# Two-layer trunk with SwiGLU, convolution mixers, windowed attention and cross-attention

A Trainium2 kernel in raw Bass, and a series of changes to it. Each change is traced through the code, then its result is given.

The kernel is written per engine: SP streams weight blocks into a ring, ScalarE and VectorE split fp32 values into high and low float32r parts, and TensorE adds three products of those parts per block. Each layer runs a SwiGLU block, a mixer, cross-attention over a memory and a second SwiGLU block. In the first layer's mixer, a 31-tap causal convolution over four chunks of `aT` is shared between GpSimd (chunk 0, with `hid` as a two-slot product buffer) and VectorE (chunks 1 to 3, issued in slices by a Python generator `taps`). TensorE then takes the mean over all four chunks of `conv` with a matmul against `ones`. Everything is ordered by hand-counted semaphores: `conv_step` counts VectorE's convolution steps, `pool_conv` GpSimd's accumulations, `tap_product` its products, and `mm_done`, `mm_read_dve` and `mm_read_act` the PSUM banks.

## The inputs

The reference program's inputs, by name, type and shape:

~~~text
x: float32 [1, 256, 1024]
mem: float32 [1, 256, 1024]
ffn1_norm: float32 [2, 1024]
ffn1_w_gu: float32 [2, 1024, 5632]
ffn1_w_down: float32 [2, 2816, 1024]
mix_norm: float32 [2, 1024]
even_w_in: float32 [1, 1024, 1792]
conv_a_w: float32 [1, 31, 512]
conv_a_b: float32 [1, 512]
conv_a_ln_g: float32 [1, 512]
conv_a_ln_b: float32 [1, 512]
swa_sinks: float32 [1, 8]
even_w_out: float32 [1, 1024, 1024]
odd_w_in: float32 [1, 1024, 3072]
sc_conv_w: float32 [1, 3, 1024]
odd_w_out: float32 [1, 1024, 1024]
xa_norm: float32 [2, 1024]
xa_mem_norm: float32 [2, 1024]
xa_wq: float32 [2, 1024, 1024]
xa_wkv: float32 [2, 1024, 2048]
xa_wo: float32 [2, 1024, 1024]
ffn2_norm: float32 [2, 1024]
ffn2_w_gu: float32 [2, 1024, 5632]
ffn2_w_down: float32 [2, 2816, 1024]
final_norm: float32 [1024]
~~~

## The kernel

This version passes the check below. Parts that the changes do not touch are left out, as marked.

~~~python
from collections import defaultdict
from contextlib import ExitStack
import concourse.bass as bass
from concourse import mybir
F32 = mybir.dt.float32
F32R = mybir.dt.float32r
I32 = mybir.dt.int32
ALU = mybir.AluOpType
ACT = mybir.ActivationFunctionType
AX = mybir.AxisListType
P = 128
D = 1024
KD = D // P
HALF = 512
TOK = 256
FF = 2816
FG = 256
GROUPS = FF // FG
CH = 512
TAPS = 31
SC_TAPS = 3
QH, KVH, HD = 8, 2, 64
XH, XHD = 4, 256
MEM = 256
RMS_EPS = 1e-6
LN_EPS = 1e-5
FAR = 1e30
RAW = 6
RING = 12
BLK = 1024
LANDED = 32
TURN_STEPS = 2
TURN_FROM, TURNS = 3, 4
QUERY_SPLITS = (1, 1, 1, 2, 1, 2, 1, 2)
TOTAL_BLOCKS = 4 * (GROUPS * 6) + 2 * 16 + (15 + KD) + (3 * KD + KD) + 2 * (KD + KD)
PER_TURN = {
    "blk": 6 * TURN_STEPS, "blk_used": 5 * TURN_STEPS, "mm": 2 * TURN_STEPS, "mm_read_dve": 2 * TURN_STEPS, "silu": 2 * TURN_STEPS,
    "tr": 2 * TURN_STEPS, "tr_hi": 2 * TURN_STEPS, "tr_read_dve": 2 * TURN_STEPS,
}
class Tally:
    def __init__(self):
        self.n = defaultdict(int)
        self.turn = None
    def at(self, name, back=0):
        v = self.n[name] - back
        return v if self.turn is None else v + self.turn * PER_TURN[name]
    def add(self, name, k=1):
        self.n[name] += k
    def leave_loop(self, turns=TURNS):
        self.turn = None
        for name, k in PER_TURN.items():
            self.n[name] += k * (turns - 1)
def trunk(nc, x, mem, ffn1_norm, ffn1_w_gu, ffn1_w_down, mix_norm, even_w_in, conv_a_w, conv_a_b, conv_a_ln_g,
          conv_a_ln_b, swa_sinks, even_w_out, odd_w_in, sc_conv_w, odd_w_out, xa_norm, xa_mem_norm, xa_wq, xa_wkv,
          xa_wo, ffn2_norm, ffn2_w_gu, ffn2_w_down, final_norm, out):
    ctx = ExitStack()
    with ctx:
        def sb(name, shape, dt=F32):
            return ctx.enter_context(nc.sbuf_tensor(name, shape, dt))
        def ps(name, shape):
            return ctx.enter_context(nc.psum_tensor(name, shape, F32))
        def sem(name):
            return ctx.enter_context(nc.semaphore(name))
# ... lines 64 to 70 left out
        mem_lo = sb("mem_lo", [P, KD, MEM], F32R)
        hid = sb("hid", [P, 2, FG])
        hidT_hi = sb("hidT_hi", [P, 2, FG // P, P], F32R)
        hidT_lo = sb("hidT_lo", [P, 2, FG // P, P], F32R)
# ... lines 75 to 77 left out
        val = sb("val", [P, MEM // P, D])
        prmT = sb("prmT", [P, CH // P, 40])
        ident = sb("ident", [P, P])
        ones = sb("ones", [P, P])
# ... lines 82 to 107 left out
        dist_int = view(3584, 2 * P)
        aT = view(0, CH // P, TAPS - 1 + TOK)
        conv = view(1144, CH // P, TOK)
        swa_qT = view(2168, QH // 2, TOK)
        swa_kT = view(3192, KVH, TOK)
# ... lines 113 to 121 left out
        ln_out = view(1144, CH // P, TOK)
        conv_part = xn[:, 0, HALF:HALF + TOK]
        pT = view(0, KD, SC_TAPS - 1 + TOK)
        gate_c = view(2064, TOK)
# ... lines 126 to 161 left out
        step = sem("step")
        conv_step = sem("conv_step")
        top_ready = sem("top_ready")
        exp_done = sem("exp_done")
        probs_ready = sem("probs_ready")
        out_hi = sem("out_hi")
        tap_product = sem("tap_product")
        pool_conv = sem("pool_conv")
        scaled = sem("scaled")
        ln_dve = sem("ln_dve")
# ... lines 172 to 178 left out
        def _(sp):
            c = Tally()
            def load(*parts):
# ... lines 182 to 185 left out
                for i, src in enumerate(parts):
                    inner = src.shape[2] if len(src.shape) == 3 else BLK
                    dst = w_raw[:, slot, :].rearrange("p (a b) -> p a b", b=inner * len(parts))
                    dst = dst[:, :, i * inner:(i + 1) * inner]
# ... lines 190 to 193 left out
            def gate_up(w, g):
                v = w.rearrange("(k p) (u f) -> p k u f", p=P, u=2)
                for kk in range(KD // 2):
                    load(*(v[:, 2 * kk:2 * kk + 2, u, bass.ds(g * FG, FG)] for u in range(2)))
            def rows(w, first, n):
                for k in range(n):
                    load(w[bass.ds((first + k) * P, P), :])
            def columns(w, first):
                load(w.rearrange("(k p) n -> p k n", p=P)[:, :, first:first + P])
            def values(w, g):
                v = w.rearrange("(k p) n -> p k n", p=P)
                for kk in range(KD // 2):
                    load(v[:, 2 * kk:2 * kk + 2, D + g * HALF:D + (g + 1) * HALF])
            def load_gain(row):
                if c.n["norms"]:
                    sp.wait_ge(xn_ready, c.n["xn"])
                sp.dma_start(gain[:, :], row.partition_broadcast(P)).then_inc(gain_landed, 16)
                c.add("norms")
            def swiglu(w_gu, w_down, next_gain, start=False):
# ... lines 213 to 215 left out
                for g in range(1, TURN_FROM):
                    gate_up(w_gu, g)
                    rows(w_down, (g - 1) * 2, 2)
                    if start and g == 1:
                        load_small()
                with sp.Fori(0, TURNS) as turn:
# ... lines 222 to 227 left out
                load_gain(next_gain)
                rows(w_down, 2 * (GROUPS - 1), 2)
            def load_small():
                sp.wait_ge(prm_zero, 1)
                sp.dma_start(prm[0:TAPS, :], conv_a_w[0]).then_inc(prm_landed, 16)
                sp.dma_start(prm[31:32, :], conv_a_b[0:1, :]).then_inc(prm_landed, 16)
                sp.dma_start(prm[32:33, :], conv_a_ln_g[0:1, :]).then_inc(prm_landed, 16)
# ... lines 235 to 242 left out
            def load_x(t):
                sp.dma_start(h[:, t, :], x[0, t * P:(t + 1) * P, :]).then_inc(x_landed[t], 16)
            load_x(0)
            load_gain(ffn1_norm[0, :])
            for layer in range(2):
# ... lines 248 to 253 left out
                if layer == 0:
# ... lines 255 to 270 left out
                    rows(even_w_out[0], 0, 4)
                else:
                    w = odd_w_in[0]
                    for n in range(KD):
# ... lines 275 to 288 left out
                rows(xa_wo[layer], 0, KD)
                swiglu(ffn2_w_gu[layer], ffn2_w_down[layer], ffn1_norm[1, :] if layer == 0 else final_norm[:])
            for t in range(2):
                for half in range(2):
# ... lines 293 to 296 left out
            sp.wait_ge(stored, 64)
        @block.gpsimd
        def _(pool):
            c = Tally()
            def made(ins):
                ins.then_inc(const_step, 1)
                c.add("const")
                pool.wait_ge(const_step, c.n["const"])
            made(nc.gpsimd.memset(half_neg[:, :], -0.5))
            made(nc.gpsimd.memset(ident[:, :], 0.0))
            nc.gpsimd.affine_select(out=ident[:, :], in_=ident[:, :], compare_op=ALU.not_equal, fill=1.0, base=0,
                                    pattern=[[-1, P]], channel_multiplier=1).then_inc(const_ready, 1)
            nc.gpsimd.memset(ones[:, :], 1.0 / CH).then_inc(const_ready, 1)
            nc.gpsimd.iota(dist_int.bitcast(I32), pattern=[[-1, 2 * P]], base=P,
                           channel_multiplier=1).then_inc(const_ready, 1)
            def power(k):
                for _ in range(k):
                    t = c.n["norm"] % 2
                    c.add("norm")
                    pool.wait_ge(ms_ready, c.n["norm"])
                    nc.gpsimd.tensor_tensor(rstd[:, t:t + 1], ms[:, t:t + 1], half_neg[:, :],
                                            ALU.pow).then_inc(rstd_ready, 1)
            power(1)
            pool.wait_ge(dist_ready, 1)
            made(nc.gpsimd.affine_select(out=dist[:, :], in_=dist[:, :], compare_op=ALU.is_ge, fill=FAR, base=P,
                                         pattern=[[-1, 2 * P]], channel_multiplier=1))
            nc.gpsimd.affine_select(out=dist[:, :], in_=dist[:, :], compare_op=ALU.is_ge, fill=FAR, base=-1,
                                    pattern=[[1, 2 * P]], channel_multiplier=-1).then_inc(const_ready, 1)
            power(1)
            power(2)
            power(2)
            pool.wait_ge(mm_read_dve, 2 * GROUPS + 1)
            def tap_of(k):
                nc.gpsimd.tensor_scalar(hid[:, k % 2, :], aT[:, 0, k:k + TOK], prmT[:, 0, k:k + 1], None,
                                        ALU.mult).then_inc(tap_product, 1)
            nc.gpsimd.tensor_scalar(conv[:, 0, :], aT[:, 0, 0:TOK], prmT[:, 0, 0:1], prmT[:, 0, 31:32], ALU.mult,
                                    ALU.add).then_inc(pool_conv, 1)
            tap_of(1)
            for k in range(1, TAPS):
                pool.wait_ge(pool_conv, k)
                if k + 1 < TAPS:
                    tap_of(k + 1)
                pool.wait_ge(tap_product, k)
                nc.gpsimd.tensor_tensor(conv[:, 0, :], conv[:, 0, :], hid[:, k % 2, :],
                                        ALU.add).then_inc(pool_conv, 1)
            pool.wait_ge(ln_dve, 1)
            nc.gpsimd.tensor_tensor(rs, var, half_neg[:, :].broadcast_to([P, 2]), ALU.pow).then_inc(ln_pool, 1)
            power(2 * 8)
        @block.scalar
        def _(act):
            c = Tally()
            xn_read = [0, 0]
            def split(k, behind=None):
                for _ in range(k):
                    n = c.n["blk"]
                    if n >= TOTAL_BLOCKS:
                        return
                    if behind == "used":
                        c.add("blk_used")
                        act.wait_ge(blk_used, c.at("blk_used"))
                    if behind == "mm":
                        act.wait_ge(mm_done, c.at("mm"))
                    if behind == "acc":
                        act.wait_ge(acc_done, c.n["acc"])
                    landed = LANDED * (n // RAW + 1)
                    if c.turn is not None:
                        landed = landed + c.turn * (LANDED * PER_TURN["blk"] // RAW)
                    act.wait_ge(raw_landed[n % RAW], landed)
                    c.add("blk")
                    nc.scalar.activation(w_hi[:, n % RING, :], w_raw[:, n % RAW, :], ACT.Copy).then_inc(blk_hi, 1)
            def load_table(function):
                act.wait_ge(const_ready, 1)
                nc.scalar.activation(warm[:, :], half_neg[:, :], function)
            def next_mm():
                bank = mm_bank[c.n["mm"] % 2]
                c.add("mm")
                act.wait_ge(mm_done, c.at("mm"))
                return bank
            def next_tr():
                bank = tr_bank[c.n["tr"] % 2]
                c.add("tr")
                act.wait_ge(tr_done, c.at("tr"))
                return bank
            def skip_mm(k=1):
                c.add("mm", k)
                c.add("mm_read_dve", k)
            def silu(t):
                bank = next_mm()
                c.add("mm_read_dve")
                nc.scalar.activation(hid[:, t, :], bank[:, 0:FG], ACT.Silu).then_inc(silu_done, 1)
            def hi_hid(t):
                bank = next_tr()
                c.add("tr_hi")
                nc.scalar.activation(hidT_hi[:, t, :, :], bank[:, 0:FG].rearrange("p (a b) -> p a b", b=P),
                                     ACT.Copy).then_inc(tr_hi, 1)
            def hi_rows(t, dst, chunks=(0, 4)):
                for k in chunks:
                    bank = next_tr()
                    xn_read[t] = c.n["tr"]
                    c.add("tr_hi")
                    nc.scalar.activation(dst[:, k:k + 4, t * P:(t + 1) * P],
                                         bank[:, :].rearrange("p (a b) -> p a b", b=P), ACT.Copy).then_inc(tr_hi, 1)
# ... lines 399 to 408 left out
            def copy_mm(dst, cols=HALF):
                bank = next_mm()
                nc.scalar.activation(dst, bank[:, 0:cols], ACT.Copy).then_inc(mm_read_act, 1)
            def copy_tr(dst):
                bank = next_tr()
                nc.scalar.activation(dst, bank[:, :], ACT.Copy).then_inc(tr_read_act, 1)
            def swiglu(with_mem, start, last):
# ... lines 416 to 452 left out
                one_step(with_mem)
                turns = TURNS - 1 if last else TURNS
                with act.Fori(0, turns) as turn:
                    c.turn = turn
                    for _ in range(TURN_STEPS):
                        one_step()
                    c.leave_loop(turns)
                if last:
                    for _ in range(TURN_STEPS):
# ... lines 462 to 475 left out
            def out_rows(turn_inside=False):
# ... lines 477 to 483 left out
                split(1, "acc")
            def key_copies(k0, k1):
                for k in range(k0, k1):
                    copy_mm(keyT[:, k, :], MEM)
                    split(1, "mm")
            def value_copies(g):
                for m in range(2):
                    copy_mm(val[:, m, g * HALF:(g + 1) * HALF])
                split(4, "mm")
            def mixer_head():
                squares_of(1, h, True)
                key_copies(0, 3)
                hi_rows(1, act_hi)
                key_copies(3, 4)
            def even_mixer():
# ... lines 499 to 552 left out
                def y_part(n):
                    act.wait_ge(ln_act, 2 + n)
                    nc.scalar.activation(act_hi[:, n, :], ln_out[:, n, :], ACT.Copy).then_inc(y_hi, 1)
                for n in range(CH // P):
                    act.wait_ge(scaled, n + 1)
                    nc.scalar.activation(ln_out[:, n, :], centred[:, n, :], ACT.Silu, bias=prmT[:, n, 33:34],
                                         scale=prmT[:, n, 32:33]).then_inc(ln_act, 1)
                    y_part(n)
                split(3, "used")
# ... lines 562 to 602 left out
                def hi_out(hd):
                    bank = next_mm()
                    c.add("mm_read_dve")
                    nc.scalar.activation(mem_hi[:, 2 * hd:2 * hd + 2, :],
                                         bank[:, :].rearrange("p (a b) -> p a b", b=TOK), ACT.Copy).then_inc(out_hi, 1)
                def copy_probs(hd):
                    bank = next_tr()
                    nc.scalar.activation(xa_pT[:, hd, :, :], bank[:, :].rearrange("p (a b) -> p a b", b=TOK),
                                         ACT.Copy).then_inc(tr_read_act, 1)
                def queries(n):
                    copy_mm(xa_qT[:, n, :], TOK)
                    split(QUERY_SPLITS[n], "mm")
# ... lines 615 to 646 left out
        def _(dve):
# ... lines 648 to 657 left out
            def chained(ins):
                ins.then_inc(step, 1)
                c.add("step")
                dve.wait_ge(step, c.n["step"])
            def next_mm():
                bank = mm_bank[c.n["mm"] % 2]
                c.add("mm")
                dve.wait_ge(mm_done, c.at("mm"))
                return bank
            def next_tr():
                bank = tr_bank[c.n["tr"] % 2]
                c.add("tr")
                c.add("tr_hi")
                dve.wait_ge(tr_hi, c.at("tr_hi"))
                return bank
            def skip_mm(k=1):
                c.add("mm", k)
                c.add("mm_read_act", k)
            def gated(t):
# ... lines 677 to 680 left out
                c.add("mm_read_dve")
                nc.vector.tensor_tensor(hid[:, t, :], hid[:, t, :], bank[:, FG:2 * FG],
                                        ALU.mult).then_inc(mm_read_dve, 1)
            def lo_hid(t):
                bank = next_tr()
                nc.vector.tensor_tensor(hidT_lo[:, t, :, :], bank[:, 0:FG].rearrange("p (a b) -> p a b", b=P),
                                        hidT_hi[:, t, :, :].bitcast(F32), ALU.subtract).then_inc(tr_read_dve, 1)
                c.add("tr_read_dve")
            def lo_rows(t, dst, hi, chunks=(0, 4)):
                for k in chunks:
                    bank = next_tr()
                    part = slice(t * P, (t + 1) * P)
                    nc.vector.tensor_tensor(dst[:, k:k + 4, part], bank[:, :].rearrange("p (a b) -> p a b", b=P),
                                            hi[:, k:k + 4, part].bitcast(F32),
                                            ALU.subtract).then_inc(tr_read_dve, 1)
                    c.add("tr_read_dve")
            def residual(t, scale):
                c.add("acc")
                dve.wait_ge(acc_done, c.n["acc"])
                for half in range(2):
                    cols = slice(half * HALF, (half + 1) * HALF)
                    nc.vector.scalar_tensor_tensor(out=h[:, t, cols], in0=acc[t][:, cols], scalar=scale,
                                                   in1=h[:, t, cols], op0=ALU.mult,
                                                   op1=ALU.add).then_inc(h_ready, 1)
                c.add("h", 2)
            def mean_square(t, eps=RMS_EPS):
                c.add("ssq", 2)
                dve.wait_ge(ssq_ready, c.n["ssq"])
                nc.vector.tensor_scalar(ms[:, t:t + 1], ssq[:, t, 0:1], ssq[:, t, 1:2], eps, ALU.add,
                                        ALU.add).then_inc(ms_ready, 1)
            def normed(t, src, g, wait_gain=False):
# ... lines 712 to 716 left out
                for half in range(2):
                    cols = slice(half * HALF, (half + 1) * HALF)
                    nc.vector.scalar_tensor_tensor(out=xn[:, t, cols], in0=src[:, t, cols], scalar=rstd[:, t:t + 1],
                                                   in1=g[:, cols], op0=ALU.mult, op1=ALU.mult).then_inc(xn_ready, 1)
                c.add("xn", 2)
            def swiglu(scale_before, with_mem, start, last):
# ... lines 723 to 739 left out
                if start:
# ... lines 741 to 743 left out
                    c.add("tr_read_dve")
                    nc.vector.tensor_copy(prmT[:, :, :], bank[:, :].rearrange("p (a b) -> p a b", b=P)[:, :, 0:40]
                                          ).then_inc(tr_read_dve, 1)
                lo_hid(0)
# ... lines 748 to 765 left out
                one_step(with_mem)
                turns = TURNS - 1 if last else TURNS
                with dve.Fori(0, turns) as turn:
                    c.turn = turn
                    for _ in range(TURN_STEPS):
                        one_step()
                    c.leave_loop(turns)
                if last:
                    for _ in range(TURN_STEPS):
# ... lines 775 to 782 left out
                gated(1)
                split(1)
                lo_hid(1)
                split(2)
                if not last:
                    lo_rows(0, act_lo, act_hi)
                split(2)
            def out_rows(turn_inside=False):
                residual(0, 1.0)
                mean_square(0)
                normed(0, h, gain, True)
                split(4)
                if turn_inside:
                    lo_rows(0, act_lo, act_hi)
                split(4)
            def mixer_head():
                residual(1, 0.5)
                mean_square(1)
                normed(1, h, gain)
                skip_mm(3)
                split(3)
                lo_rows(1, act_lo, act_hi)
                skip_mm()
                split(1)
            def even_mixer():
                mixer_head()
                nc.vector.memset(aT[:, :, 0:TAPS - 1], 0.0).then_inc(pad_zero, 1)
                dve.wait_ge(pad_zero, 1)
                tokens = []
                def taps():
                    lead = (TAPS + 1) // 2
                    turns = [(n, conv[:, n, :], k) for k in range(TAPS) for n in (1, 2)]
                    turns += [(3, to, k + at) for k in range(lead)
                              for to, at in ((conv[:, 3, :], 0), (conv_part, lead)) if k + at < TAPS]
                    for n, to, k in turns:
                        c.add("conv")
                        taken = aT[:, n, k:k + TOK]
                        if k == 0:
                            dve.wait_ge(mm_read_dve, tokens[n])
                            nc.vector.tensor_scalar(to, taken, prmT[:, n, 0:1], prmT[:, n, 31:32], ALU.mult,
                                                    ALU.add).then_inc(conv_step, 1)
                        elif n == 3 and k == lead:
                            nc.vector.tensor_scalar(to, taken, prmT[:, n, k:k + 1], None,
                                                    ALU.mult).then_inc(conv_step, 1)
                        else:
                            dve.wait_ge(conv_step, c.n["conv"] - 2)
                            nc.vector.scalar_tensor_tensor(out=to, in0=taken, scalar=prmT[:, n, k:k + 1], in1=to,
                                                           op0=ALU.mult, op1=ALU.add).then_inc(conv_step, 1)
                        yield
                    dve.wait_ge(conv_step, c.n["conv"])
                    c.add("conv")
                    nc.vector.tensor_tensor(conv[:, 3, :], conv[:, 3, :], conv_part, ALU.add).then_inc(conv_step, 1)
                conv_taps = taps()
                def tap(k):
                    for _ in range(k):
                        next(conv_taps, None)
                for n in range(CH // P):
                    skip_mm()
                    split(1)
                    bank = next_mm()
                    dve.wait_ge(mm_read_act, c.n["mm_read_act"])
                    c.add("mm_read_dve")
                    nc.vector.tensor_tensor(aT[:, n, TAPS - 1:TAPS - 1 + TOK], sig, bank[:, 0:TOK],
                                            ALU.mult).then_inc(mm_read_dve, 1)
                    tokens.append(c.n["mm_read_dve"])
                    split(1)
                    if n >= 2:
                        tap(5)
                for n in range(QH // 2 + KVH + 1):
                    skip_mm()
                    split(1)
                    tap(4 if n < QH // 2 + KVH else 2)
                skip_mm()
                slopes = [2.0 ** (-8.0 * (hd + 1) / QH) for hd in range(QH)]
                def scores(t, first, count, width):
                    bank = next_mm()
                    c.add("mm_read_dve")
                    away = dist[:, 2 * P - width:2 * P]
                    for i in range(count):
                        hd = first + 2 * i
                        ins = nc.vector.scalar_tensor_tensor(
                            out=swa_p[t][:, hd * width:(hd + 1) * width], in0=away, scalar=-slopes[hd] * HD ** 0.5,
                            in1=bank[:, i * width:(i + 1) * width], op0=ALU.mult, op1=ALU.add)
                    ins.then_inc(mm_read_dve, 1)
                    dve.wait_ge(mm_read_dve, c.n["mm_read_dve"])
# ... lines 868 to 870 left out
                def maxima(t):
                    chained(nc.vector.scalar_tensor_tensor(out=neg[:, t, :], in0=top[:, t, :], scalar=HD ** -0.5,
                                                           in1=sink[:, :], op0=ALU.mult, op1=ALU.max))
                    chained(nc.vector.tensor_tensor(top[:, t, :], sink[:, :], neg[:, t, :], ALU.subtract))
                    nc.vector.tensor_scalar(neg[:, t, :], neg[:, t, :], -1.0, None, ALU.mult).then_inc(top_ready, 1)
                def sums(t):
                    c.add("exp", QH + 1)
                    dve.wait_ge(exp_done, c.n["exp"])
                    chained(nc.vector.tensor_tensor(den[:, t, :], den[:, t, :], esink[:, t, :], ALU.add))
                    chained(nc.vector.reciprocal(rinv[:, t, :], den[:, t, :]))
                def heads_out(t):
                    bank = next_mm()
                    c.add("mm_read_dve")
                    nc.vector.tensor_tensor(xn[:, t, 0:HALF].rearrange("p (a b) -> p a b", b=HD),
                                            bank[:, :].rearrange("p (a b) -> p a b", b=HD),
                                            rinv[:, t, :].unsqueeze(2).broadcast_to([P, QH, HD]),
                                            ALU.mult).then_inc(mm_read_dve, 1)
                skip_mm()
                for odd in range(2):
                    scores(0, odd, 4, P)
                maxima(0)
                split(1)
                tap(1)
                skip_mm()
                for j in range(2):
                    scores(1, j, 2, 2 * P)
                split(1)
                tap(6)
                sums(0)
                skip_mm()
                scores(1, 4, 2, 2 * P)
                heads_out(0)
                scores(1, 5, 2, 2 * P)
                maxima(1)
                split(1)
                tap(12)
                skip_mm()
                split(1)
                c.add("tr", 2)
                lo_rows(0, act_lo, act_hi, (4,))
                tap(14)
                skip_mm()
                c.add("tr", 4)
                sums(1)
                skip_mm()
                tap(14)
                heads_out(1)
                tap(6)
                lo_rows(1, act_lo, act_hi, (4,))
                tap(CH // P * TAPS)
                bank = next_mm()
                c.add("mm_read_dve")
                over_chunks = [P, CH // P, TOK]
                nc.vector.tensor_tensor(centred, conv, bank[:, 0:TOK].unsqueeze(1).broadcast_to(over_chunks),
                                        ALU.subtract).then_inc(mm_read_dve, 1)
                split(2)
                bank = next_mm()
                nc.vector.tensor_scalar(var, bank[:, 0:2], LN_EPS, None, ALU.add).then_inc(ln_dve, 1)
                dve.wait_ge(ln_pool, 1)
                for t in range(2):
                    nc.vector.tensor_scalar(diag[:, t, :], ident[:, :], rs[:, t:t + 1], float(CH), ALU.mult,
                                            ALU.mult).then_inc(ln_dve, 1)
                split(2)
                bank = next_mm()
                for n in range(CH // P):
                    nc.vector.tensor_tensor(centred[:, n, :], centred[:, n, :], bank[:, 0:TOK],
                                            ALU.mult).then_inc(scaled, 1)
                for n in range(CH // P):
                    dve.wait_ge(y_hi, n + 1)
                    nc.vector.tensor_tensor(act_lo[:, n, :], ln_out[:, n, :], act_hi[:, n, :].bitcast(F32),
                                            ALU.subtract).then_inc(y_ready, 1)
                split(4)
                residual(0, 1.0)
                mean_square(0)
                normed(0, h, gain, True)
                split(4)
            def odd_mixer():
                mixer_head()
                nc.vector.memset(pT[:, :, 0:SC_TAPS - 1], 0.0).then_inc(pad_zero, 1)
                dve.wait_ge(pad_zero, 2)
                for n in range(KD):
# ... lines 952 to 956 left out
                    nc.vector.tensor_tensor(pT[:, n, SC_TAPS - 1:SC_TAPS - 1 + TOK], gate_c, bank[:, 0:TOK],
                                            ALU.mult).then_inc(mm_read_dve, 1)
                    dve.wait_ge(mm_read_dve, c.n["mm_read_dve"])
                    w = prmT[:, n % 4, 34 + 3 * (n // 4):37 + 3 * (n // 4)]
                    chained(nc.vector.tensor_scalar(sc_acc, pT[:, n, 0:TOK], w[:, 0:1], None, ALU.mult))
                    split(1)
                    for k in range(1, SC_TAPS):
                        chained(nc.vector.scalar_tensor_tensor(out=sc_acc, in0=pT[:, n, k:k + TOK],
                                                               scalar=w[:, k:k + 1], in1=sc_acc, op0=ALU.mult,
                                                               op1=ALU.add))
                    bank = next_mm()
                    c.add("mm_read_dve")
                    nc.vector.tensor_tensor(sc_y[:, n, :], sc_acc, bank[:, 0:TOK], ALU.mult).then_inc(mm_read_dve, 1)
                    split(1)
                dve.wait_ge(mm_read_dve, c.n["mm_read_dve"])
# ... lines 972 to 982 left out
            def cross_attention():
# ... lines 984 to 991 left out
                def maxima(hd):
                    bank = next_mm()
                    s = bank[:, :].rearrange("p (a b) -> p a b", b=MEM)
                    chained(nc.vector.tensor_reduce(top[:, :, hd], s, AX.X, ALU.max))
                    nc.vector.tensor_scalar(neg[:, :, hd], top[:, :, hd], -(XHD ** -0.5), None,
                                            ALU.mult).then_inc(top_ready, 1)
                def probs(hd):
                    c.add("exp", 2)
                    dve.wait_ge(exp_done, c.n["exp"])
                    chained(nc.vector.reciprocal(rinv[:, :, hd], den[:, :, hd]))
                    nc.vector.tensor_tensor(xa_p[:, hd, :, :], xa_p[:, hd, :, :],
                                            rinv[:, :, hd].unsqueeze(2).broadcast_to([P, 2, MEM]),
                                            ALU.mult).then_inc(probs_ready, 1)
                def lo_out(hd):
                    bank = next_mm()
# ... lines 1007 to 1012 left out
                def queries(n):
                    skip_mm()
                    split(QUERY_SPLITS[n])
# ... lines 1016 to 1035 left out
            split(3)
            swiglu(None, True, True, False)
            even_mixer()
            cross_attention()
# ... lines 1040 to 1048 left out
        def _(pe):
            c = Tally()
            mm_free = [None, None]
            tr_free = [None, None]
            def start_mm():
                if c.turn is not None:
                    pe.wait_ge(mm_read_dve, c.at("mm_read_dve", 1))
                elif mm_free[0]:
                    pe.wait_ge(*mm_free[0])
                return mm_bank[c.n["mm"] % 2]
            def end_mm(ins, reader):
                ins.then_inc(mm_done, 1)
                c.add("mm")
                if isinstance(reader, tuple):
                    freed = reader
                elif reader == "dve":
                    c.add("mm_read_dve")
                    freed = (mm_read_dve, c.n["mm_read_dve"])
                else:
                    c.add("mm_read_act")
                    freed = (mm_read_act, c.n["mm_read_act"])
                mm_free[0], mm_free[1] = mm_free[1], freed
            def start_tr():
                if c.turn is not None:
                    pe.wait_ge(tr_read_dve, c.at("tr_read_dve", 1))
                elif tr_free[0]:
                    pe.wait_ge(*tr_free[0])
                return tr_bank[c.n["tr"] % 2]
            def end_tr(ins, reader="dve"):
                ins.then_inc(tr_done, 1)
                c.add("tr")
                name, s = ("tr_read_dve", tr_read_dve) if reader == "dve" else ("tr_read_act", tr_read_act)
                c.add(name)
                tr_free[0], tr_free[1] = tr_free[1], (s, c.n[name])
            def take(n):
                value = n + 1
                if c.turn is not None:
                    value = value + c.turn * PER_TURN["blk"]
                pe.wait_ge(blk_ready, value)
            def products(out_ap, stat, mov, first, last):
                pairs = ((stat[0], mov[0]), (stat[0], mov[1]), (stat[1], mov[0]))
                for i, (a, b) in enumerate(pairs):
                    ins = nc.tensor.matmul(out_ap, a, b, start=first and i == 0, stop=last and i == 2)
                return ins
            def tile_of(pair, k, t):
                return tuple(a[:, k, t * P:(t + 1) * P] for a in pair)
# ... lines 1095 to 1109 left out
            def gu(t, n):
                gate_up(t, n, t == 1)
            def turn_hid(t, job):
                bank = start_tr()
                pe.wait_ge(mm_read_dve, c.at("mm_read_dve", job))
                for i in range(FG // P):
                    ins = nc.tensor.transpose(bank[:, i * P:(i + 1) * P], hid[:, t, i * P:(i + 1) * P], ident[:, :])
                end_tr(ins)
# ... lines 1118 to 1133 left out
            def acc_free(t):
                if c.n["sums"]:
                    pe.wait_ge(h_ready, 4 * (c.n["sums"] - 1) + 2 * (t + 1))
# ... lines 1137 to 1145 left out
            def swiglu(with_mem, start, last):
# ... lines 1147 to 1189 left out
                if not last:
                    turn_rows(0)
                down(1, m, 0 if last else 2, last=True)
                c.n["blk"] = m + 2
                c.add("sums")
            def chunk(pair, reader):
# ... lines 1196 to 1204 left out
                c.add("blk")
            def values(before_end=None):
                n = c.n["blk"]
                for m in range(2):
                    bank = start_mm()
                    for kk in range(4):
                        take(n + kk)
                        if m == 1 and kk == 3 and before_end:
                            before_end()
                        for j in range(2):
# ... lines 1215 to 1223 left out
            def out_rows(pair=act_pair, before=(), turn_inside=False):
                n = c.n["blk"]
                before = dict(before)
                for t in range(2):
                    acc_free(t)
                    for k in range(KD):
                        if t == 0:
                            take(n + k)
                            if k in before:
                                before[k]()
                        if t == 1 and k == 4 and turn_inside:
                            turn_rows(0)
                        down_chunk(t, n + k, tile_of(pair, k, t), k == 0, k == KD - 1)
                c.add("blk", KD)
                c.add("sums")
            def mixer_head():
                for _ in range(3):
                    chunk(mem_pair, "act")
                turn_rows(1)
                chunk(mem_pair, "act")
                pe.wait_ge(tr_read_dve, c.n["tr_read_dve"])
            def even_mixer():
# ... lines 1246 to 1274 left out
                def turn_probs(t, n0, n1):
                    for n in range(n0, n1):
                        bank = start_tr()
                        pe.wait_ge(exp_done, (2 * n + 2 + QH + 1) if t else (4 * n + 4))
                        for j in range(4):
                            at = n * HALF + j * P
                            ins = nc.tensor.transpose(bank[:, j * P:(j + 1) * P], swa_p[t][:, at:at + P], ident[:, :])
                        end_tr(ins, "act")
                def heads_out(t):
                    bank = start_mm()
                    pe.wait_ge(tr_read_act, c.n["tr_read_act"])
                    for hd in range(QH):
                        kv = hd // (QH // KVH)
                        for j in range(t + 1):
                            at = (hd * (t + 1) + j) * P
                            ins = nc.tensor.matmul(bank[:, hd * HD:(hd + 1) * HD], swa_pT[at // HALF][:, at % HALF:at % HALF + P],
                                                   swa_v[:, j, kv * HD:(kv + 1) * HD], start=j == 0, stop=j == t)
                    end_mm(ins, "dve")
                    return c.n["mm_read_dve"]
                def turn_out(t, ready):
                    bank = start_tr()
                    pe.wait_ge(mm_read_dve, ready)
                    for j in range(4):
                        ins = nc.tensor.transpose(bank[:, j * P:(j + 1) * P], xn[:, t, j * P:(j + 1) * P],
                                                  ident[:, :])
                    end_tr(ins)
# ... lines 1301 to 1305 left out
                    scores(1, j, 2)
                chunk(mem_pair, "act")
                turn_probs(0, 0, 2)
                scores(1, 4, 2)
                out0 = heads_out(0)
                scores(1, 5, 2)
                chunk(mem_pair, "act")
                turn_out(0, out0)
                operand0 = c.n["tr_read_dve"]
                fill = values()
                next(fill)
                turn_probs(1, 0, 2)
                next(fill)
                next(fill, None)
                turn_probs(1, 2, 4)
                n = c.n["blk"]
                def out_part(t, k):
                    at = n + (k + 4) % KD
                    if t == 0:
                        take(at)
                        if k < 4:
                            pe.wait_ge(y_ready, k + 1)
                    down_chunk(t, at, tile_of(act_pair, k, t), k == 4, k == 3)
                acc_free(0)
                pe.wait_ge(tr_read_dve, operand0)
                out_part(0, 4)
                out1 = heads_out(1)
                out_part(0, 5)
                turn_out(1, out1)
                bank = start_mm()
                pe.wait_ge(conv_step, (CH // P - 1) * TAPS + 1)
                pe.wait_ge(pool_conv, TAPS)
                for k in range(CH // P):
                    ins = nc.tensor.matmul(bank[:, 0:TOK], ones[:, :], conv[:, k, :], start=k == 0,
                                           stop=k == CH // P - 1)
                end_mm(ins, "dve")
                out_part(0, 6)
                out_part(0, 7)
                bank = start_mm()
                pe.wait_ge(ln_act, 1)
                for t in range(2):
                    for k in range(CH // P):
                        ins = nc.tensor.matmul(bank[:, t:t + 1], squares[:, k, t * P:(t + 1) * P], ones[:, 0:1],
                                               start=k == 0, stop=k == CH // P - 1)
                end_mm(ins, (ln_dve, 1))
                acc_free(1)
                pe.wait_ge(tr_read_dve, c.n["tr_read_dve"])
                out_part(1, 4)
                out_part(1, 5)
                bank = start_mm()
                pe.wait_ge(ln_dve, 3)
                ins = nc.tensor.matmul(bank[:, 0:TOK], ones[:, :], diag.rearrange("p a b -> p (a b)"), start=True,
                                       stop=True)
                end_mm(ins, (scaled, CH // P))
                out_part(1, 6)
                out_part(1, 7)
                for t in range(2):
                    for k in range(4):
                        out_part(t, k)
                c.add("blk", KD)
                c.add("sums")
# ... lines 1367 to 1378 left out
            def cross_attention(n):
# ... lines 1380 to 1382 left out
                next(fill)
                next(fill, None)
                exp_base = 2 * (QH + 1) + 2 * XH * n
                probs_read, out_read = {}, {}
                def scores(hd):
                    bank = start_mm()
                    pe.wait_ge(mm_read_act, c.n["mm_read_act"] - (1 if hd + 1 < XH else 0))
                    for t in range(2):
                        for q in (2 * hd, 2 * hd + 1):
# ... lines 1392 to 1426 left out
                def operand(hd):
                    return lambda: pe.wait_ge(mm_read_dve, out_read[hd])
# ... lines 1429 to 1440 left out
_INS = ["x", "mem", "ffn1_norm", "ffn1_w_gu", "ffn1_w_down", "mix_norm", "even_w_in", "conv_a_w", "conv_a_b",
        "conv_a_ln_g", "conv_a_ln_b", "swa_sinks", "even_w_out", "odd_w_in", "sc_conv_w", "odd_w_out", "xa_norm",
        "xa_mem_norm", "xa_wq", "xa_wkv", "xa_wo", "ffn2_norm", "ffn2_w_gu", "ffn2_w_down", "final_norm"]
def kernel(**inputs):
# ... lines 1445 to 1449 left out
    for name in _INS:
        a = np.ascontiguousarray(inputs[name])
        arrays[f"in_{name}"] = a
        args.append(nc.dram_tensor(f"in_{name}", a.shape, mybir.dt.from_np(a.dtype), kind="ExternalInput").ap())
    out = nc.dram_tensor("out_0", (1, TOK, D), F32, kind="ExternalOutput").ap()
# ... lines 1455 to 1458 left out
~~~

## The check

Each version is built for the chip and then run in the instruction-level simulator with its race detector on. The run must end, and the outputs must be finite and agree with the reference within bounds. A version can fail by a data race (a PSUM bank conflict among them), a semaphore race, a deadlock, NaN or inf, wrong values, a read of memory that it has not written, or a refusal by the build. The simulator fills memory that was never written with NaN and refuses most reads of bytes that still belong to an earlier tile.

## Change 1, to the kernel above

~~~diff
--- before.py
+++ after.py
@@ -18,6 +18,7 @@
 GROUPS = FF // FG
 CH = 512
 TAPS = 31
+POOL_TAP = 21
 SC_TAPS = 3
 QH, KVH, HD = 8, 2, 64
 XH, XHD = 4, 256
@@ -325,20 +326,27 @@
             power(1)
             power(2)
             power(2)
-            pool.wait_ge(mm_read_dve, 2 * GROUPS + 1)
-            def tap_of(k):
-                nc.gpsimd.tensor_scalar(hid[:, k % 2, :], aT[:, 0, k:k + TOK], prmT[:, 0, k:k + 1], None,
-                                        ALU.mult).then_inc(tap_product, 1)
-            nc.gpsimd.tensor_scalar(conv[:, 0, :], aT[:, 0, 0:TOK], prmT[:, 0, 0:1], prmT[:, 0, 31:32], ALU.mult,
-                                    ALU.add).then_inc(pool_conv, 1)
-            tap_of(1)
-            for k in range(1, TAPS):
-                pool.wait_ge(pool_conv, k)
-                if k + 1 < TAPS:
-                    tap_of(k + 1)
-                pool.wait_ge(tap_product, k)
-                nc.gpsimd.tensor_tensor(conv[:, 0, :], conv[:, 0, :], hid[:, k % 2, :],
-                                        ALU.add).then_inc(pool_conv, 1)
+            def convolved(n, to, k0, k1):
+                pool.wait_ge(mm_read_dve, 2 * GROUPS + 1 + n)
+                done = c.n["pool_conv"]
+                if done:
+                    pool.wait_ge(pool_conv, done)
+                def tap_of(k):
+                    nc.gpsimd.tensor_scalar(hid[:, k % 2, :], aT[:, n, k:k + TOK], prmT[:, n, k:k + 1], None,
+                                            ALU.mult).then_inc(tap_product, 1)
+                nc.gpsimd.tensor_scalar(to, aT[:, n, k0:k0 + TOK], prmT[:, n, k0:k0 + 1],
+                                        prmT[:, n, 31:32] if k0 == 0 else 0.0, ALU.mult, ALU.add).then_inc(pool_conv, 1)
+                tap_of(k0 + 1)
+                for k in range(k0 + 1, k1):
+                    pool.wait_ge(pool_conv, done + k - k0)
+                    if k + 1 < k1:
+                        tap_of(k + 1)
+                    c.add("tap_product")
+                    pool.wait_ge(tap_product, c.n["tap_product"])
+                    nc.gpsimd.tensor_tensor(to, to, hid[:, k % 2, :], ALU.add).then_inc(pool_conv, 1)
+                c.add("pool_conv", k1 - k0)
+            convolved(0, conv[:, 0, :], 0, TAPS)
+            convolved(3, conv_part, POOL_TAP, TAPS)
             pool.wait_ge(ln_dve, 1)
             nc.gpsimd.tensor_tensor(rs, var, half_neg[:, :].broadcast_to([P, 2]), ALU.pow).then_inc(ln_pool, 1)
             power(2 * 8)
@@ -810,26 +818,26 @@
                 dve.wait_ge(pad_zero, 1)
                 tokens = []
                 def taps():
-                    lead = (TAPS + 1) // 2
-                    turns = [(n, conv[:, n, :], k) for k in range(TAPS) for n in (1, 2)]
-                    turns += [(3, to, k + at) for k in range(lead)
-                              for to, at in ((conv[:, 3, :], 0), (conv_part, lead)) if k + at < TAPS]
-                    for n, to, k in turns:
+                    lead = TAPS - POOL_TAP
+                    turns = [(n, k) for k in range(lead) for n in (1, 2)]
+                    turns += [(n, k) for k in range(lead, TAPS) for n in (1, 2, 3)]
+                    for n, k in turns:
+                        if n == 3:
+                            k -= lead
                         c.add("conv")
                         taken = aT[:, n, k:k + TOK]
                         if k == 0:
                             dve.wait_ge(mm_read_dve, tokens[n])
-                            nc.vector.tensor_scalar(to, taken, prmT[:, n, 0:1], prmT[:, n, 31:32], ALU.mult,
-                                                    ALU.add).then_inc(conv_step, 1)
-                        elif n == 3 and k == lead:
-                            nc.vector.tensor_scalar(to, taken, prmT[:, n, k:k + 1], None,
-                                                    ALU.mult).then_inc(conv_step, 1)
+                            nc.vector.tensor_scalar(conv[:, n, :], taken, prmT[:, n, 0:1], prmT[:, n, 31:32],
+                                                    ALU.mult, ALU.add).then_inc(conv_step, 1)
                         else:
                             dve.wait_ge(conv_step, c.n["conv"] - 2)
-                            nc.vector.scalar_tensor_tensor(out=to, in0=taken, scalar=prmT[:, n, k:k + 1], in1=to,
-                                                           op0=ALU.mult, op1=ALU.add).then_inc(conv_step, 1)
+                            nc.vector.scalar_tensor_tensor(out=conv[:, n, :], in0=taken, scalar=prmT[:, n, k:k + 1],
+                                                           in1=conv[:, n, :], op0=ALU.mult,
+                                                           op1=ALU.add).then_inc(conv_step, 1)
                         yield
                     dve.wait_ge(conv_step, c.n["conv"])
+                    dve.wait_ge(pool_conv, 2 * TAPS - POOL_TAP)
                     c.add("conv")
                     nc.vector.tensor_tensor(conv[:, 3, :], conv[:, 3, :], conv_part, ALU.add).then_inc(conv_step, 1)
                 conv_taps = taps()
@@ -1333,7 +1341,7 @@
                 out_part(0, 5)
                 turn_out(1, out1)
                 bank = start_mm()
-                pe.wait_ge(conv_step, (CH // P - 1) * TAPS + 1)
+                pe.wait_ge(conv_step, 2 * TAPS + POOL_TAP + 1)
                 pe.wait_ge(pool_conv, TAPS)
                 for k in range(CH // P):
                     ins = nc.tensor.matmul(bank[:, 0:TOK], ones[:, :], conv[:, k, :], start=k == 0,
~~~

The change moves the later taps of chunk 3, from POOL_TAP on, to GpSimd, which accumulates them in conv_part after chunk 0, and reorders the DVE taps to match. Two things are to be checked: whether conv_step and pool_conv reach the values awaited by exactly the steps those waits protect, and whether the second convolved call touches hid, aT and conv_part only when their earlier accesses are finished.

Chunk 0's call issues one starting step and 30 additions, so `pool_conv` gets 31; `convolved(3, conv_part, POOL_TAP, TAPS)` gives 1 + 9 more, 41 in all. On DVE `lead` is 10: 20 steps for chunks 1 and 2, then 21 rounds of three, 83 increments of `conv_step`. The addition waits for 83 and for `2 * TAPS - POOL_TAP` = 41 and is itself number 84, which is PE's `2 * TAPS + POOL_TAP + 1`. PE's `pool_conv` wait of 31 covers `conv[:, 0, :]`.

The second call waits for `mm_read_dve` 26, three products past chunk 0's 23, so `aT[:, 3, :]` is written. `pool.wait_ge(pool_conv, done)` with 31 covers the addition of k = 30, the last reader of `hid[:, 0, :]`, which `tap_of(22)` overwrites. Inside, `done + k - k0` covers addition k - 1, whose slot `tap_of(k + 1)` refills. `conv_part` is columns 512 to 767 of `xn[:, 0]`, and `heads_out(0)` writes 0 to 511. Before `aT`, DVE's `lo_rows(0, act_lo, act_hi)` had waited on row 0's transposes. DVE reads `conv_part` only after 41.

Verdict: it passes the check.

Result: the version passed the check.

## Change 2, on top of change 1

~~~diff
--- before.py
+++ after.py
@@ -18,7 +18,7 @@
 GROUPS = FF // FG
 CH = 512
 TAPS = 31
-POOL_TAP = 21
+POOL_TAP = 19
 SC_TAPS = 3
 QH, KVH, HD = 8, 2, 64
 XH, XHD = 4, 256
@@ -836,10 +836,6 @@
                                                            in1=conv[:, n, :], op0=ALU.mult,
                                                            op1=ALU.add).then_inc(conv_step, 1)
                         yield
-                    dve.wait_ge(conv_step, c.n["conv"])
-                    dve.wait_ge(pool_conv, 2 * TAPS - POOL_TAP)
-                    c.add("conv")
-                    nc.vector.tensor_tensor(conv[:, 3, :], conv[:, 3, :], conv_part, ALU.add).then_inc(conv_step, 1)
                 conv_taps = taps()
                 def tap(k):
                     for _ in range(k):
@@ -921,11 +917,15 @@
                 c.add("tr", 4)
                 sums(1)
                 skip_mm()
-                tap(14)
+                tap(10)
                 heads_out(1)
-                tap(6)
+                tap(10)
                 lo_rows(1, act_lo, act_hi, (4,))
                 tap(CH // P * TAPS)
+                dve.wait_ge(conv_step, c.n["conv"])
+                dve.wait_ge(pool_conv, 2 * TAPS - POOL_TAP)
+                c.add("conv")
+                nc.vector.tensor_tensor(conv[:, 3, :], conv[:, 3, :], conv_part, ALU.add).then_inc(conv_step, 1)
                 bank = next_mm()
                 c.add("mm_read_dve")
                 over_chunks = [P, CH // P, TOK]
~~~

The change lowers POOL_TAP to 19, moves the addition of conv_part out of the taps generator to a place after the last tap call, and redistributes two tap counts. Two things are to be checked: whether every generator step has been issued and counted when DVE reads c.n["conv"] for the moved wait, and whether the conv_step value PE awaits is reached only by the moved addition.

With POOL_TAP at 19, `lead` is 12, so `taps` yields 12 × 2 + 19 × 3 = 81 steps. Each does `c.add("conv")` and issues its instruction before `yield`. The two loops draw 10 and 26 steps, then the calls draw 1, 6, 12, 14 and 10, which makes 79. The second `tap(10)` issues steps 80 and 81; its third `next` ends the generator, and `tap(CH // P * TAPS)` draws nothing. The moved wait therefore reads `c.n["conv"]` as 81 with every step issued. The `pool_conv` wait is 62 - 19 = 43, and GpSimd supplies 31 + 12.

The moved addition is held behind `conv_step` 81, so it alone makes 82, and PE awaits 62 + 19 + 1 = 82. DVE reaches it after `heads_out(1)` and `lo_rows(1, act_lo, act_hi, (4,))`. PE issues the matmuls of its `heads_out(1)` and then `turn_out(1, out1)` ahead of its `conv_step` wait, so neither DVE call needs anything behind that wait. The ones matmul sees all four finished chunks.

Verdict: it passes the check.

Result: the version passed the check.

## Change 3, on top of change 2

~~~diff
--- before.py
+++ after.py
@@ -18,7 +18,7 @@
 GROUPS = FF // FG
 CH = 512
 TAPS = 31
-POOL_TAP = 19
+POOL_TAP = 21
 SC_TAPS = 3
 QH, KVH, HD = 8, 2, 64
 XH, XHD = 4, 256
~~~

The change sets POOL_TAP from 19 to 21, so DVE takes two more taps of chunk 3 and GpSimd two fewer. Two things are to be checked: whether the conv_step and pool_conv totals follow POOL_TAP to the values DVE and PE await, and whether the tap calls drain the longer taps generator before the addition of conv_part into conv[:, 3, :].

With POOL_TAP at 21, `lead` is 31 - 21 = 10. The list has 10 rounds of two and 21 rounds of three, 83 steps, and `k -= lead` gives chunk 3 taps 0 to 20. GpSimd's `convolved(3, conv_part, POOL_TAP, TAPS)` takes 21 to 30, so all 31 are covered once. Its ten increments follow chunk 0's 31, making 41, and DVE's `2 * TAPS - POOL_TAP` is 41. The addition raises `conv_step` from 83 to 84, and PE's `2 * TAPS + POOL_TAP + 1` is 84.

The loops draw 10 and 26 steps and the later calls 1, 6, 12, 14 and 10, which is 79. After `heads_out(1)` the second `tap(10)` issues steps 80 to 83, and its fifth `next` ends the generator, before `tap(CH // P * TAPS)` is reached. Step 83 is chunk 3's tap 20. `c.n["conv"]` is then 83, so `dve.wait_ge(conv_step, c.n["conv"])` holds the addition until the last write of `conv[:, 3, :]` has finished, and the 41 holds it until `conv_part` is complete.

Verdict: it passes the check.

Result: the version passed the check.

## Change 4, on top of change 1

~~~diff
--- before.py
+++ after.py
@@ -18,7 +18,7 @@
 GROUPS = FF // FG
 CH = 512
 TAPS = 31
-POOL_TAP = 21
+POOL_TAP = 19
 SC_TAPS = 3
 QH, KVH, HD = 8, 2, 64
 XH, XHD = 4, 256
~~~

The change sets POOL_TAP from 21 to 19, handing two more taps of chunk 3 to GpSimd while the tap calls keep their counts. Two things are to be checked: whether the pool_conv wait inside taps, wherever a tap call now reaches it, depends on nothing DVE issues later, and whether the lead computed from POOL_TAP keeps each step behind the previous write of its conv chunk.

`lead` is now 12 and the generator has 24 + 57 = 81 steps. The calls ahead of the second `tap(14)` draw 10, 26, 1, 6, 12 and 14, which is 69. That `tap(14)` issues 12 more, and its thirteenth `next` runs the tail: DVE waits for `conv_step` 81 and `pool_conv` 43 before its `heads_out(1)`. GpSimd supplies 31 + 12 = 43. Its two calls wait on `mm_read_dve` 23 and 26, raised by the four `aT` products DVE issued in its first loop, and otherwise on its own `pool_conv` and `tap_product`. Nothing behind DVE's wait feeds them. The addition is increment 82, PE's 62 + 19 + 1.

Step i, unless its k is 0, waits for `c.n["conv"] - 2`, that is i - 2. In the first 24 steps a chunk's previous write is i - 2. From step 25 rounds have three steps: 25 needs 23, 26 needs 24, and later ones need i - 3. Chunk 3 opens at step 27 with k = 0 and waits on `tokens[3]`. The Trainium skill's page "PSUM — Partial Sum Buffer" states that the VectorE queue is strict FIFO, so the count names exactly those steps.

Verdict: it passes the check.

Result: the version passed the check.

## Change 5, on top of change 2

~~~diff
--- before.py
+++ after.py
@@ -18,7 +18,7 @@
 GROUPS = FF // FG
 CH = 512
 TAPS = 31
-POOL_TAP = 19
+POOL_TAP = 21
 SC_TAPS = 3
 QH, KVH, HD = 8, 2, 64
 XH, XHD = 4, 256
@@ -1341,7 +1341,7 @@
                 out_part(0, 5)
                 turn_out(1, out1)
                 bank = start_mm()
-                pe.wait_ge(conv_step, 2 * TAPS + POOL_TAP + 1)
+                pe.wait_ge(conv_step, (CH // P - 1) * TAPS + 1)
                 pe.wait_ge(pool_conv, TAPS)
                 for k in range(CH // P):
                     ins = nc.tensor.matmul(bank[:, 0:TOK], ones[:, :], conv[:, k, :], start=k == 0,
~~~

The change sets POOL_TAP from 19 to 21 and rewrites the conv_step value that PE awaits before the ones matmul as (CH // P - 1) * TAPS + 1. Two things are to be checked: whether the conv_step increments DVE issues arrive at that value exactly with the addition of conv_part, and whether the pool_conv increments from both convolved calls reach 2 * TAPS - POOL_TAP.

`lead` is 31 - 21 = 10, so `taps` issues 20 + 63 = 83 steps, each with one `conv_step` increment. The tap calls exhaust it before the addition, which waits for `c.n["conv"]` = 83 and makes 84. PE now awaits (4 - 1) × 31 + 1 = 94. That counts 31 taps for chunk 3, but taps 21 to 30 belong to GpSimd and are counted on `pool_conv`; exactly ten increments are missing.

On the other count, GpSimd gives 31 + 10 = 41, and `2 * TAPS - POOL_TAP` is 41, so that wait ends and the addition is carried out.

DVE's next call is `bank = next_mm()` for the subtraction into `centred`. It waits on `mm_done` for the ones matmul, whose `end_mm(ins, "dve")` stands behind PE's wait for 94. PE waits for ten increments from DVE, and DVE, stopped at 84, waits for PE's matmul. The write of `var` that raises `ln_dve` is behind the same DVE wait, so GpSimd's `pool.wait_ge(ln_dve, 1)` is stuck as well. The run cannot end.

Verdict: it deadlocks.

Result: the version deadlocked.

~~~text
DeadlockException: Deadlock detected!
simulate(): machine quiescent with 32 timeline(s) still parked — deadlock:
  core 0 I-1418: parked on SemWait { wait: SyncWait { sync_type: semaphore, id: 143, ant_name: Some("ln_dve"), wait_mode: sem_ge_imm, wait_value: Some(1), wait_reg: None }, receive_overhead_ns: 35 }
  core 0 I-1420: parked on DeviceAcquire { device: Engine { engine: Pool, component: WAIT_STAGE }, role: OTHER, parts: DeviceParts { mask: 65535, mode: 0 } }
  core 0 I-1422: parked on DeviceAcquire { device: Engine { engine: Pool, component: WAIT_STAGE }, role: OTHER, parts: DeviceParts { mask: 65535, mode: 0 } }
  core 0 I-1424: parked on DeviceAcquire { device: Engine { engine: Pool, component: WAIT_STAGE }, role: OTHER, parts: DeviceParts { mask: 65535, mode: 0 } }
[cut]
~~~
